# Software pipelining of the RMS-norm loops in the first mixer phase and at the end of the MoE phase, with a separate square output and a moved gain buffer

A Trainium2 kernel in raw Bass, reviewed for correctness before it was run.

## The reference

~~~python
import jax, jax.numpy as jnp
from jax import lax
import numpy as np
D_MODEL = 1024
BATCH = 1
SEQ = 1024
DEPTH = 2
CHUNK = 64
N_EVEN = (DEPTH + 1) // 2
N_ODD = DEPTH // 2
RMS_EPS = 1e-6
RWKV_WIDTH = D_MODEL // 2
RWKV_HEAD_DIM = 64
RWKV_HEADS = RWKV_WIDTH // RWKV_HEAD_DIM
RWKV_DECAY_RANK = 64
RWKV_A_RANK = 64
RWKV_GATE_RANK = 128
RWKV_COLS = 3 * RWKV_WIDTH + RWKV_DECAY_RANK + RWKV_A_RANK + RWKV_GATE_RANK
RWKV_GN_EPS = 64e-5
LRU_WIDTH = D_MODEL // 2
LRU_BLOCKS = 8
LRU_BLOCK_DIM = LRU_WIDTH // LRU_BLOCKS
CONV_WIDTH = 4
LRU_C = 8.0
LRU_COLS = 2 * LRU_WIDTH
AB_COLS = RWKV_COLS + LRU_COLS
AB_MIX_WIDTH = RWKV_WIDTH + LRU_WIDTH
HGRN_WIDTH = D_MODEL
HGRN_EXPAND = 128
HGRN_HEADS = HGRN_WIDTH // HGRN_EXPAND
HGRN_COLS = 4 * HGRN_WIDTH
N_GROUPS = 4
EXPERTS_PER_GROUP = 8
N_EXPERTS = N_GROUPS * EXPERTS_PER_GROUP
TOP_K = 2
EXPERT_FF = 512
ROUTE_BLOCK = 128
kernel_name = "hybrid_rwkv7_rglru_hgrn2_hmoe"
def rmsnorm(x, g):
    xf = x.astype(jnp.float32)
    y = xf * lax.rsqrt(jnp.mean(xf * xf, -1, keepdims=True) + RMS_EPS)
    return (y * g.astype(jnp.float32)).astype(x.dtype)
def token_shift(p, mu):
    prev = jnp.pad(p, ((0, 0), (1, 0), (0, 0)))[:, :-1]
    return p + (prev - p) * mu
def split_heads(t, heads):
    b, s, w = t.shape
    return t.reshape(b, s, heads, w // heads).astype(jnp.float32)
def rwkv7_recurrence(r, w, k, v, kk, a):
    b, _, h, n = r.shape
    def step(S, inp):
        r_t, w_t, k_t, v_t, kk_t, a_t = inp
        sa = jnp.einsum('bhvk,bhk->bhv', S, -kk_t)
        S = (S * w_t[:, :, None, :] + sa[..., None] * (kk_t * a_t)[:, :, None, :]
             + v_t[..., None] * k_t[:, :, None, :])
        return S, jnp.einsum('bhvk,bhk->bhv', S, r_t)
    xs = tuple(jnp.moveaxis(t, 1, 0) for t in (r, w, k, v, kk, a))
    _, y = lax.scan(step, jnp.zeros((b, h, n, n), jnp.float32), xs)
    return jnp.moveaxis(y, 0, 1)
def rwkv7_mixer(p, mu, w0, w2, a0, a2, g2, k_k, k_a, r_k, ln_w, ln_b):
    b, s, _ = p.shape
    p = token_shift(p, mu)
    idx = [RWKV_WIDTH, 2 * RWKV_WIDTH, 3 * RWKV_WIDTH,
           3 * RWKV_WIDTH + RWKV_DECAY_RANK, 3 * RWKV_WIDTH + RWKV_DECAY_RANK + RWKV_A_RANK]
    r, k, v, wl, al, gl = jnp.split(p, idx, axis=-1)
    w = -jax.nn.softplus(-(w0 + jnp.tanh(wl) @ w2)) - 0.5
    decay = jnp.exp(-jnp.exp(w.astype(jnp.float32)))
    a = jax.nn.sigmoid(a0 + al @ a2)
    g = jax.nn.sigmoid(gl) @ g2
    kk = split_heads(k * k_k, RWKV_HEADS)
    kk = kk / jnp.maximum(jnp.linalg.norm(kk, axis=-1, keepdims=True), 1e-12)
    k = k * (1.0 + (a - 1.0) * k_a)
    rh, kh, vh = (split_heads(t, RWKV_HEADS) for t in (r, k, v))
    y = rwkv7_recurrence(rh, split_heads(decay, RWKV_HEADS), kh, vh, kk,
                         split_heads(a, RWKV_HEADS))
    mean = jnp.mean(y, -1, keepdims=True)
    var = jnp.mean(jnp.square(y - mean), -1, keepdims=True)
    y = ((y - mean) * lax.rsqrt(var + RWKV_GN_EPS)).reshape(b, s, RWKV_WIDTH)
    y = y * ln_w + ln_b
    bonus = jnp.sum(rh * kh * r_k.astype(jnp.float32), -1, keepdims=True) * vh
    return ((y + bonus.reshape(b, s, RWKV_WIDTH)) * g).astype(p.dtype)
def rglru_mixer(p, conv_w, conv_b, w_a, b_a, w_x, b_x, lam):
    b, s, _ = p.shape
    gate, xb = jnp.split(p, [LRU_WIDTH], axis=-1)
    xc = lax.conv_general_dilated(xb, conv_w[:, None, :], window_strides=(1,),
                                  padding=[(CONV_WIDTH - 1, 0)],
                                  dimension_numbers=('NWC', 'WIO', 'NWC'),
                                  feature_group_count=LRU_WIDTH) + conv_b
    xg = xc.reshape(b, s, LRU_BLOCKS, LRU_BLOCK_DIM)
    r = jax.nn.sigmoid(jnp.einsum('btnd,nde->btne', xg, w_a).reshape(b, s, LRU_WIDTH) + b_a)
    i = jax.nn.sigmoid(jnp.einsum('btnd,nde->btne', xg, w_x).reshape(b, s, LRU_WIDTH) + b_x)
    log_a = -LRU_C * r.astype(jnp.float32) * jax.nn.softplus(-lam.astype(jnp.float32))
    a = jnp.exp(log_a)
    u = jnp.sqrt(-jnp.expm1(2.0 * log_a)) * i.astype(jnp.float32) * xc.astype(jnp.float32)
    def combine(c1, c2):
        return c1[0] * c2[0], c2[0] * c1[1] + c2[1]
    _, h = lax.associative_scan(combine, (a, u), axis=1)
    return (h * jax.nn.gelu(gate.astype(jnp.float32))).astype(p.dtype)
def gla_chunkwise(q, k, v, log_f):
    b, s, h, dk = q.shape
    dv = v.shape[-1]
    n_chunks = s // CHUNK
    def to_chunks(t):
        return t.reshape(b, n_chunks, CHUNK, h, t.shape[-1]).transpose(1, 0, 3, 2, 4)
    mask = jnp.tril(jnp.ones((CHUNK, CHUNK), dtype=bool))[:, :, None]
    def step(S, inp):
        q_c, k_c, v_c, lf_c = inp
        bc = jnp.cumsum(lf_c, axis=2)
        diff = bc[:, :, :, None, :] - bc[:, :, None, :, :]
        dec = jnp.exp(jnp.where(mask, diff, -jnp.inf))
        scores = jnp.einsum('bhtd,bhsd,bhtsd->bhts', q_c, k_c, dec)
        o = (jnp.einsum('bhts,bhsv->bhtv', scores, v_c)
             + jnp.einsum('bhtd,bhdv->bhtv', q_c * jnp.exp(bc), S))
        bl = bc[:, :, -1:, :]
        S = (jnp.exp(bl[:, :, 0, :])[..., None] * S
             + jnp.einsum('bhsd,bhsv->bhdv', k_c * jnp.exp(bl - bc), v_c))
        return S, o
    xs = tuple(to_chunks(t) for t in (q, k, v, log_f))
    _, o = lax.scan(step, jnp.zeros((b, h, dk, dv), jnp.float32), xs)
    return o.transpose(1, 0, 3, 2, 4).reshape(b, s, h, dv)
def hgrn2_mixer(hn, w_in, lower_bound, norm_w, w_out):
    b, s, _ = hn.shape
    q, f, i, g = jnp.split(hn @ w_in, 4, axis=-1)
    q = jax.nn.silu(q.astype(jnp.float32))
    fg = lower_bound + (1.0 - lower_bound) * jax.nn.sigmoid(f.astype(jnp.float32))
    k = 1.0 - fg
    log_f = jnp.log(fg)
    o = gla_chunkwise(split_heads(q, HGRN_HEADS), split_heads(k, HGRN_HEADS),
                      split_heads(i, HGRN_HEADS), split_heads(log_f, HGRN_HEADS))
    o = o * lax.rsqrt(jnp.mean(o * o, -1, keepdims=True) + RMS_EPS)
    o = o.reshape(b, s, HGRN_WIDTH) * norm_w * jax.nn.silu(g.astype(jnp.float32))
    return o.astype(hn.dtype) @ w_out
def hier_moe(hn, w_group, b_group, w_expert, b_expert, w_gate, w_up, w_down):
    b, s, d = hn.shape
    n_tok = b * s
    xf = hn.reshape(n_tok, d)
    g_logits = (xf @ w_group + b_group).astype(jnp.float32)
    g_sel = jnp.argmax(g_logits, -1)
    g_gate = jnp.take_along_axis(jax.nn.softmax(g_logits, -1), g_sel[:, None], 1)
    e_logits = (xf @ w_expert + b_expert).astype(jnp.float32).reshape(n_tok, N_GROUPS, EXPERTS_PER_GROUP)
    e_logits = jnp.take_along_axis(e_logits, g_sel[:, None, None], 1)[:, 0]
    top_v, top_i = lax.top_k(jax.nn.softmax(e_logits, -1), TOP_K)
    gates = (g_gate * top_v / jnp.sum(top_v, -1, keepdims=True)).reshape(-1)
    e_flat = (g_sel[:, None] * EXPERTS_PER_GROUP + top_i).reshape(-1).astype(jnp.int32)
    n_assign = n_tok * TOP_K
    tok = jnp.arange(n_assign, dtype=jnp.int32) // TOP_K
    order = jnp.argsort(e_flat)
    e_sorted = e_flat[order]
    counts = jnp.zeros((N_EXPERTS,), jnp.int32).at[e_flat].add(1)
    padded = (counts + ROUTE_BLOCK - 1) // ROUTE_BLOCK * ROUTE_BLOCK
    start = jnp.cumsum(counts) - counts
    pend = jnp.cumsum(padded)
    pstart = pend - padded
    dest = pstart[e_sorted] + jnp.arange(n_assign, dtype=jnp.int32) - start[e_sorted]
    n_blocks = (n_assign + ROUTE_BLOCK - 1) // ROUTE_BLOCK + N_EXPERTS
    n_rows = n_blocks * ROUTE_BLOCK
    row_tok = jnp.full((n_rows,), n_tok, jnp.int32).at[dest].set(tok[order])
    row_gate = jnp.zeros((n_rows,), hn.dtype).at[dest].set(gates[order].astype(hn.dtype))
    block_e = jnp.clip(jnp.searchsorted(pend, jnp.arange(n_blocks, dtype=jnp.int32) * ROUTE_BLOCK,
                                        side='right'), 0, N_EXPERTS - 1)
    x_pad = jnp.concatenate([xf, jnp.zeros((1, d), xf.dtype)], 0)
    xs = x_pad[row_tok].reshape(n_blocks, ROUTE_BLOCK, d)
    def expert_block(args):
        xb, e = args
        hid = jax.nn.silu(xb @ w_gate[e]) * (xb @ w_up[e])
        return hid @ w_down[e]
    ys = lax.map(expert_block, (xs, block_e)).reshape(n_rows, d)
    out = jax.ops.segment_sum(ys * row_gate[:, None], row_tok, num_segments=n_tok + 1)[:n_tok]
    return out.reshape(b, s, d)
def setup_inputs(seed: int = 0) -> dict:
    key = jax.random.key(seed)
    keys = iter(jax.random.split(key, 48))
    def nrm(shape, scale):
        return jax.random.normal(next(keys), shape, jnp.float32) * scale
    def gain(shape, base=1.0):
        return base + nrm(shape, 0.01)
    lam_u = jax.random.uniform(next(keys), (N_EVEN, LRU_WIDTH), jnp.float32, 0.9, 0.999)
    lam_a = lam_u ** (1.0 / LRU_C)
    return {
        "x": nrm((BATCH, SEQ, D_MODEL), 1.0),
        "norm_mix": gain((DEPTH, D_MODEL)),
        "norm_ffn": gain((DEPTH, D_MODEL)),
        "norm_final": gain((D_MODEL,)),
        "ab_w_in": nrm((N_EVEN, D_MODEL, AB_COLS), D_MODEL ** -0.5),
        "rw_mu": jax.random.uniform(next(keys), (N_EVEN, RWKV_COLS), jnp.float32),
        "rw_w0": jax.random.uniform(next(keys), (N_EVEN, RWKV_WIDTH), jnp.float32, -6.0, -0.5),
        "rw_w2": nrm((N_EVEN, RWKV_DECAY_RANK, RWKV_WIDTH), 0.5 * RWKV_DECAY_RANK ** -0.5),
        "rw_a0": nrm((N_EVEN, RWKV_WIDTH), 0.1),
        "rw_a2": nrm((N_EVEN, RWKV_A_RANK, RWKV_WIDTH), RWKV_A_RANK ** -0.5),
        "rw_g2": nrm((N_EVEN, RWKV_GATE_RANK, RWKV_WIDTH), RWKV_GATE_RANK ** -0.5),
        "rw_k_k": gain((N_EVEN, RWKV_WIDTH), 0.85),
        "rw_k_a": gain((N_EVEN, RWKV_WIDTH)),
        "rw_r_k": nrm((N_EVEN, RWKV_HEADS, RWKV_HEAD_DIM), 0.1),
        "rw_ln_w": gain((N_EVEN, RWKV_WIDTH)),
        "rw_ln_b": nrm((N_EVEN, RWKV_WIDTH), 0.01),
        "lru_conv_w": nrm((N_EVEN, CONV_WIDTH, LRU_WIDTH), CONV_WIDTH ** -0.5),
        "lru_conv_b": nrm((N_EVEN, LRU_WIDTH), 0.01),
        "lru_w_a": nrm((N_EVEN, LRU_BLOCKS, LRU_BLOCK_DIM, LRU_BLOCK_DIM), LRU_BLOCK_DIM ** -0.5),
        "lru_b_a": nrm((N_EVEN, LRU_WIDTH), 0.01),
        "lru_w_x": nrm((N_EVEN, LRU_BLOCKS, LRU_BLOCK_DIM, LRU_BLOCK_DIM), LRU_BLOCK_DIM ** -0.5),
        "lru_b_x": nrm((N_EVEN, LRU_WIDTH), 0.01),
        "lru_lambda": jnp.log(lam_a) - jnp.log1p(-lam_a),
        "ab_w_out": nrm((N_EVEN, AB_MIX_WIDTH, D_MODEL), AB_MIX_WIDTH ** -0.5),
        "c_w_in": nrm((N_ODD, D_MODEL, HGRN_COLS), D_MODEL ** -0.5),
        "c_lower_bound": nrm((DEPTH, HGRN_WIDTH), 0.1),
        "c_norm_w": gain((N_ODD, HGRN_WIDTH)),
        "c_w_out": nrm((N_ODD, HGRN_WIDTH, D_MODEL), HGRN_WIDTH ** -0.5),
        "moe_w_group": nrm((DEPTH, D_MODEL, N_GROUPS), D_MODEL ** -0.5),
        "moe_b_group": nrm((DEPTH, N_GROUPS), 0.01),
        "moe_w_expert": nrm((DEPTH, D_MODEL, N_EXPERTS), D_MODEL ** -0.5),
        "moe_b_expert": nrm((DEPTH, N_EXPERTS), 0.01),
        "moe_w_gate": nrm((DEPTH, N_EXPERTS, D_MODEL, EXPERT_FF), D_MODEL ** -0.5),
        "moe_w_up": nrm((DEPTH, N_EXPERTS, D_MODEL, EXPERT_FF), D_MODEL ** -0.5),
        "moe_w_down": nrm((DEPTH, N_EXPERTS, EXPERT_FF, D_MODEL), EXPERT_FF ** -0.5),
    }
def reference(x, norm_mix, norm_ffn, norm_final,
              ab_w_in, rw_mu, rw_w0, rw_w2, rw_a0, rw_a2, rw_g2, rw_k_k, rw_k_a, rw_r_k,
              rw_ln_w, rw_ln_b,
              lru_conv_w, lru_conv_b, lru_w_a, lru_b_a, lru_w_x, lru_b_x, lru_lambda, ab_w_out,
              c_w_in, c_lower_bound, c_norm_w, c_w_out,
              moe_w_group, moe_b_group, moe_w_expert, moe_b_expert, moe_w_gate, moe_w_up,
              moe_w_down):
    lbs = jnp.cumsum(jax.nn.softmax(c_lower_bound.astype(jnp.float32), axis=0), axis=0)
    lbs = lbs - lbs[0]
    for layer in range(DEPTH):
        j = layer // 2
        hn = rmsnorm(x, norm_mix[layer])
        if layer % 2 == 0:
            p = hn @ ab_w_in[j]
            ya = rwkv7_mixer(p[..., :RWKV_COLS], rw_mu[j], rw_w0[j], rw_w2[j], rw_a0[j],
                             rw_a2[j], rw_g2[j], rw_k_k[j], rw_k_a[j], rw_r_k[j],
                             rw_ln_w[j], rw_ln_b[j])
            yb = rglru_mixer(p[..., RWKV_COLS:], lru_conv_w[j], lru_conv_b[j], lru_w_a[j],
                             lru_b_a[j], lru_w_x[j], lru_b_x[j], lru_lambda[j])
            x = x + jnp.concatenate([ya, yb], axis=-1) @ ab_w_out[j]
        else:
            x = x + hgrn2_mixer(hn, c_w_in[j], lbs[layer], c_norm_w[j], c_w_out[j])
        hn = rmsnorm(x, norm_ffn[layer])
        x = x + hier_moe(hn, moe_w_group[layer], moe_b_group[layer], moe_w_expert[layer],
                         moe_b_expert[layer], moe_w_gate[layer], moe_w_up[layer],
                         moe_w_down[layer])
    return rmsnorm(x, norm_final)
_drawn_inputs = setup_inputs
def setup_inputs(seed=0):
    import zlib
    import numpy as np
    out = dict(_drawn_inputs(seed))
    spreads = {}
    factors = {'norm_final': 189.185,
     'rw_k_k': 29.867,
     'rw_ln_b': 8.538,
     'lru_b_a': 21.893,
     'lru_b_x': 14.764,
     'c_lower_bound': 3.902,
     'c_norm_w': 131.851,
     'rw_k_a': 3.501,
     'rw_ln_w': 9.886,
     'moe_b_group': 7.854,
     'moe_b_expert': 9.293,
     'norm_ffn': 3.007}
    for name, (base, spread) in spreads.items():
        noise = np.random.default_rng([zlib.crc32(name.encode()), seed]).standard_normal(out[name].shape)
        drawn = base * np.exp(spread * noise) if base else spread * noise
        out[name] = __import__('jax').numpy.asarray(drawn.astype(out[name].dtype))
    for name, factor in factors.items():
        out[name] = (out[name] * factor).astype(out[name].dtype)
    return out
~~~

## The kernel before

This version passed the check below.

Parts that the change does not touch are left out, as marked.

~~~python
from contextlib import ExitStack, contextmanager
import concourse.bass as bass
from concourse import mybir
F32 = mybir.dt.float32
F32R = mybir.dt.float32r
I32 = mybir.dt.int32
U32 = mybir.dt.uint32
ALU = mybir.AluOpType
ACT = mybir.ActivationFunctionType
AX = mybir.AxisListType
P = 128
D = 1024
S = 1024
KT = D // P
TT = S // P
HALF = 512
NH = S // HALF
EPS = 1e-6
W_RW = D // 2
NPAIR = W_RW // P
HD = 64
GN_EPS = 64e-5
AB_COLS = 3 * W_RW + 64 + 64 + 128 + D
AB_TILES = AB_COLS // P
T_R, T_GATE, T_K, T_V, T_WA, T_G, T_XB = 0, 4, 8, 12, 16, 17, 18
RW_TILES = AB_TILES - 8
NCH = S // HD
LEVELS = (1, 2, 4, 8, 16, 32)
HEADS = 8
HLEVELS = (64, 32, 16, 8, 4, 2, 1)
NG, EPG, NE, FF = 4, 8, 32, 512
NOV = 2 * S // P
NBLK = NE + NOV
BIG = 1.0e30
# ... lines 35 to 45 left out
def phase(nc, c):
    with ExitStack() as ctx:
        held, sems, tag = ExitStack(), [], nc.next_id()
        def sem(name, by_pool_dma=False):
            if by_pool_dma:
                return c.ctx.enter_context(nc.semaphore(f"{name}_{tag}"))
            s = held.enter_context(nc.semaphore(f"{name}_{tag}"))
            sems.append(s)
            return s
        def sb(name, shape, dt=F32):
            return ctx.enter_context(nc.sbuf_tensor(f"{name}_{tag}", shape, dt))
# ... lines 57 to 70 left out
def mix_in(nc, c, a, proj, h_T, h_low, b):
# ... lines 72 to 77 left out
    COLS = [18, 19, 12, 14, 15, 20, 21, 16, 17, *range(4, 8), 13, *range(0, 4), *range(8, 12)]
    SLOT = [T_XB, T_XB + 1, T_WA, T_GATE, T_GATE + 1, T_XB + 2, T_XB + 3, T_GATE + 2, T_GATE + 3,
            *range(T_K, T_K + 4), T_G, *range(T_R, T_R + 4), *range(T_V, T_V + 4)]
    N = len(COLS)
    WA, K0, G, R0, V0 = 2, 9, 13, 14, 18
    XB, GATE = (0, 1, 5, 6), (3, 4, 7, 8)
    mixes = [i for i in range(N) if COLS[i] < RW_TILES]
    mixed_by = {i: n + 1 for n, i in enumerate(mixes)}
    LAST_K = T_K + 3
    RATE = 0.6065306597126334
    with phase(nc, c) as (sem, sb):
# ... lines 89 to 127 left out
        with nc.Block() as block:
            @block.sync
            def _(sp):
# ... lines 131 to 135 left out
                for t in range(2):
                    sp.dma_start(c.res[:, t, :], x[t * P:(t + 1) * P, :]).then_inc(x_in[t], 16)
                sp.dma_start(gb, a["norm_mix"][0].partition_broadcast(P)).then_inc(gain_in, 16)
                for t in range(2, 4):
                    sp.dma_start(c.res[:, t, :], x[t * P:(t + 1) * P, :]).then_inc(x_in[t], 16)
                weights(0)
                for t in range(4, TT):
                    sp.dma_start(c.res[:, t, :], x[t * P:(t + 1) * P, :]).then_inc(x_in[t], 16)
                weights(1)
                w_a = a["lru_w_a"][0].rearrange("(j p) d e -> (p d) j e", p=2)
# ... lines 146 to 159 left out
            PARS = 16 * 16
# ... lines 161 to 192 left out
            MADE = 8
# ... lines 194 to 281 left out
            def _(act):
                def square(t):
                    act.wait_ge(x_in[t], 16)
                    act.activation(hn[:, t, :], c.res[:, t, :], ACT.Square, accum_out=ss[:, t:t + 1]).then_inc(squared, 1)
                def root(t):
                    act.wait_ge(var_ready, t + 1)
                    act.activation(std[:, t:t + 1], var[:, t:t + 1], ACT.Sqrt).then_inc(std_ready, 1)
# ... lines 289 to 349 left out
                def key_squares(j):
# ... lines 351 to 353 left out
                    act.wait_ge(kk_done, j + 1)
                    act.activation(B4[j], kk[:, j, :], ACT.Square).then_inc(kk_squared, 1)
                def key_factor(j):
                    act.wait_ge(kk_summed, j + 1)
# ... lines 358 to 364 left out
                    for j in js:
                        act.wait_ge(kk_log, j + 1)
                        act.activation(B4[j], B4[j], ACT.Exp, scale=-0.5).then_inc(kk_root, 1)
                def exps(js):
                    for j in js:
                        act.wait_ge(first_ready, j + 1)
                        act.activation(ab[:, j, :], ab[:, j, :], ACT.Exp, scale=-RATE).then_inc(b3_done, 1)
                    for j in js:
                        act.wait_ge(kk_done_v, j + 1)
                        act.activation(B4[j], B2[j], ACT.Exp, scale=RATE).then_inc(b4_done, 1)
                        act.wait_ge(b4_done, j + 1)
                        act.activation(B2[j], B2[j], ACT.Exp, scale=-RATE).then_inc(b2_done, 1)
                for t in range(TT):
                    square(t)
                    if t:
                        high(t - 1)
                    root(t)
                    if t == 3:
                        weight_high(0)
                    if t == 5:
                        weight_high(1)
                high(TT - 1)
                act.wait_ge(par_in, PARS)
                act.wait_ge(mu_made, 1)
                for i in range(N):
                    evac(i)
                    if i + 2 < N:
                        weight_high(i + 2)
                    if i == 0:
# ... lines 394 to 435 left out
            def _(dve):
                ch = Chain(dve, order)
                def mean_square(t):
                    dve.wait_ge(squared, t + 1)
                    dve.tensor_scalar(var[:, t:t + 1], ss[:, t:t + 1], 1.0 / D, EPS, ALU.mult, ALU.add).then_inc(var_ready, 1)
                def rows(t):
                    dve.wait_ge(std_ready, t + 1)
                    ch(dve.reciprocal(rstd[:, t:t + 1], std[:, t:t + 1]))
                    dve.scalar_tensor_tensor(out=hn[:, t, :], in0=c.res[:, t, :], scalar=rstd[:, t:t + 1], in1=gb,
                                             op0=ALU.mult, op1=ALU.mult).then_inc(hn_ready, 1)
                def low(t):
# ... lines 447 to 532 left out
                        ch(dve.tensor_tensor(bb[:, j, :], bb[:, j, :], kk[:, j, :], ALU.mult))
                    for j in js:
                        dve.wait_ge(b3_done, j + 1)
                        dve.scalar_tensor_tensor(out=ab[:, j, :], in0=kk[:, j, :], scalar=-1.0, in1=ab[:, j, :], op0=ALU.mult, op1=ALU.mult)
                        dve.wait_ge(b4_done, j + 1)
                        dve.tensor_tensor(bb[:, j, :], bb[:, j, :], B4[j], ALU.mult)
                        dve.tensor_tensor(k[:, j, :], k[:, j, :], B4[j], ALU.mult).then_inc(b4_used, 1)
                def queries(j):
                    dve.wait_ge(mixed, mixed_by[R0 + j])
                    dve.wait_ge(b2_done, j + 1)
                    dve.tensor_tensor(r[:, j, :], r[:, j, :], B2[j], ALU.mult).then_inc(done, 1)
                dve.wait_ge(gain_in, 16)
                for t in range(TT):
                    mean_square(t)
                    if t:
                        low(t - 1)
                    rows(t)
                    if t == 3:
                        weight_low(0)
                    if t == 5:
                        weight_low(1)
                low(TT - 1)
                dve.wait_ge(par_in, PARS)
                rates()
                dve.wait_ge(made, MADE)
                for i in range(N):
                    if i in mixed_by:
                        shift(i)
                    if i + 2 < N:
# ... lines 562 to 588 left out
def rwkv_chunks(nc, c, a, proj, b):
# ... lines 590 to 592 left out
    NI = 2 * NPAIR
    NTURN = NCH // 2
    NLV = len(LEVELS) - 1
    W = NPAIR * HD
    with phase(nc, c) as (sem, sb):
# ... lines 598 to 607 left out
        SS = sb("state", [P, 2, NPAIR, HD])
# ... lines 609 to 611 left out
        early = c.w_out_rows[:].rearrange("p k n -> p (k n)")
        at = 0
        def part(n):
            nonlocal at
            at += n
            return early[:, at - n:at]
        LO = part(NLV * NI * HD).rearrange("p (l i n) -> p l i n", l=NLV, i=NI)
        LT, MT = (part(4 * NI * HD).rearrange("p (f i m n) -> p f i m n", f=2, i=NI, m=2) for _ in range(2))
        X = part(2 * NI * HD).rearrange("p (f i n) -> p f i n", f=2, i=NI)
        LW = part(NI * HD).rearrange("p (i n) -> p i n", i=NI)
        tok = sb("row_major", [P, 3, 3, NI, HD])
        XT = sb("x_inv_t", [P, 3, NI, HD])
        MK, RB = sb("masked_k", [P, 2, 2, NI, HD]), sb("masked_rb", [P, 2, NI, HD])
        U, SA = (sb(n, [P, 2, NPAIR, HD]) for n in ("u_rows", "sa_rows"))
# ... lines 626 to 630 left out
        B_SUM, B_C, B_V, B_GATE = (0, 1, 2), (0, 1), (2, 3), (4, 5)
# ... lines 632 to 637 left out
        ROWS = ((k, 2, 2), (v, 0, 0), (bb, 1, 1))
# ... lines 639 to 646 left out
        with nc.Block() as block:
# ... lines 648 to 658 left out
            def _(pe):
# ... lines 660 to 684 left out
                def gates(u):
# ... lines 686 to 691 left out
                    pe.matmul(ps[:, B_GATE[u % 2], :], g2[:, j * P:(j + 1) * P], gl[:, half(u)], start=True, stop=True).then_inc(g_summed, 1)
                def rows(f, m):
                    src, bk, _ = ROWS[m]
                    if f:
# ... lines 696 to 761 left out
                def ds(f, ci):
# ... lines 763 to 768 left out
                    last.then_inc(ds_done, 1)
                def y_rows(f, ci):
                    pe.wait_ge(sa_copied, 2 * f + ci + 1)
                    for j in range(NPAIR):
# ... lines 773 to 867 left out
            def _(act):
# ... lines 869 to 895 left out
                def y_out(f, ci):
                    act.wait_ge(y_done, 2 * f + ci + 1)
                    act.copy(y[:, :, chunk(f, ci)], o_y.rearrange("p (j n) -> p j n", j=NPAIR)).then_inc(y_copied, 1)
                def square(u):
                    act.wait_ge(centred, u + 1)
                    if u >= 2:
                        act.wait_ge(var_summed, u - 1)
                    act.activation(sq[:, u % 2, :], ps[:, B_C[u % 2], :], ACT.Square).then_inc(squared, 1)
                def inverse_root(u):
                    act.wait_ge(var_summed, u + 1)
# ... lines 906 to 1067 left out
def moe(nc, c, a, layer, y, w_out, next_gain, fetch=None, early=False, split=None, h_high=None, h_low=None, next_w=None, out=None):
    gain = a["norm_ffn"][layer]
    last_norm = h_high is None
    w_gate, w_up, w_down = a["moe_w_gate"][layer], a["moe_w_up"][layer], a["moe_w_down"][layer]
    NL = NG + NE
    GU, DN = FF * KT // D, FF // P
    NPC = 2 * GU + DN
    KP = KT // GU
    FAR = 8192.0
    with phase(nc, c) as (sem, sb):
# ... lines 1078 to 1082 left out
        wo_high, wo_low, y_high, y_low, y_used, projected, added = (
            sem(n) for n in ("wo_high", "wo_low", "y_high", "y_low", "y_used", "projected", "added"))
        next_in, combined, next_squared, next_var, next_std, next_ready, next_turned, high_done, low_done, kept = (
            sem(n) for n in ("next_in", "combined", "next_squared", "next_var", "next_std", "next_ready", "next_turned",
                             "high_done", "low_done", "kept"))
        order, summed, group_shift, group_exp, pair_shift, pair_exp, picked, ranked, spread, placed, tables = (
# ... lines 1089 to 1101 left out
        def lay(first, *rest):
            for tensors in rest:
                with ExitStack() as under:
                    for name, dt, shape in tensors:
                        at[name] = under.enter_context(nc.sbuf_tensor(f"{name}_moe{layer}", shape, dt))[:]
            for name, dt, shape in first:
                at[name] = sb(name, shape, dt)[:]
        at = {}
        f32 = lambda name, *shape: (name, F32, [P, *shape])
        f32r = lambda name, *shape: (name, F32R, [P, *shape])
        lay([f32r("w_high", NPC, D), f32r("w_low", NPC, D)],
            [f32("y_in_place", KT, S), f32r("wo_high", KT, D), f32r("wo_low", KT, D)],
            [f32("w_high_first", NPC, D), f32("w_low_first", 2 * GU, D),
             f32("prod", TT, EPG, NG), *(f32(n, TT, EPG) for n in ("e_logits", "e_rest", "e_hot1", "e_hot2")),
             f32("sel", 2, NE, TT), f32("rank_sel", 2, NE, TT),
             *(f32(n, NE, TT) for n in ("sel_both", "counts", "rank", "far")), f32("cmp_blocks", NE, EPG),
             *(f32(n, NE) for n in ("n_blocks", "over", "over_end", "jump")), *(f32(n, 2 * TT) for n in ("row_f", "block_f", "pos_f")),
             f32("cmp_over", NOV, NE), f32("over_expert", NOV), f32("turns_cmp", NOV // 2), f32("turns_f", 1),
             *(f32(n, NBLK) for n in ("no_row", "place_f", "second"))],
            [f32("out_rows", TT, D)])
        lay([f32("w_raw", NPC, D)],
            [f32("raw_first", 2 * GU, D), f32("hn", 2, D), f32("h_T", 2, KT, P)])
        lay([f32r("x_high", 2, KT, P), f32r("x_low", 2, KT, P)],
            [f32("at_pos", 2 * TT, P), f32("reach", 2 * TT, NBLK + 1), f32("at_block", 2 * TT, NBLK)],
            [f32("next_rows", 2, D), f32("next_gain", D), *(f32(n, TT) for n in ("next_sums", "next_var", "next_std", "next_rstd"))])
        lay([f32("hidden", FF), f32r("hidden_high", DN, P), f32r("hidden_low", DN, P)],
            [f32("w_router", KT, NL), f32("b_router", NL), f32("tokens_before", P), f32("iota", P), f32("iota_128", EPG),
             f32("block_bounds", NBLK + 1), f32("expert_rows_at", NE), f32("restart", NE, TT), f32("place", 2, TT),
             *(f32(n, TT) for n in ("square_sums", "var", "std", "rstd")), f32("logits", TT, NL),
             *(f32(n, TT) for n in ("gmax", "gsum", "ggate", "m1", "m2", "rden", "first")),
             *(f32(n, TT, NG) for n in ("g_shift", "g_sel", "g_tmp"))])
        lay([f32("y_rows", D)], [f32("gain_rows", D)])
        lay([f32("x_rows", D)], [f32("row_scale", TT, P)])
        xg, scale_by = at["x_rows"], at["row_scale"]
        gate = sb("gate_of", [P, 2, TT])
        src_tok, dst_row = sb("token_of_row", [P, NBLK], I32), sb("place_of_row", [P, NBLK], I32)
        block_expert, n_turns = sb("block_expert", [P, NBLK], I32), sb("turns", [P, 2], I32)
        idx = sb("row_index", [P, 2], I32)
        raw, wh, wl, xh, xl = (at[n] for n in ("w_raw", "w_high", "w_low", "x_high", "x_low"))
        hid, hh, hl, yb = (at[n] for n in ("hidden", "hidden_high", "hidden_low", "y_rows"))
        wo_h, wo_l, hn, h_T, gb = (at[n] for n in ("wo_high", "wo_low", "hn", "h_T", "gain_rows"))
        w_rows = c.w_out_rows if early else raw
        if split is not None:
            wo_h, wo_l = split
        at_pos, reach, at_blk = at["at_pos"], at["reach"], at["at_block"]
        wr, bias, upper, it = (at[n] for n in ("w_router", "b_router", "tokens_before", "iota"))
        i128, bounds, e_rows, restart, place = (at[n] for n in ("iota_128", "block_bounds", "expert_rows_at", "restart", "place"))
        ss, var, std, rstd, lg = (at[n] for n in ("square_sums", "var", "std", "rstd", "logits"))
        col = {n: at[n] for n in ("gmax", "gsum", "ggate", "m1", "m2", "rden", "first")}
        gsh, gsel, gtmp = (at[n] for n in ("g_shift", "g_sel", "g_tmp"))
        prod, ex, ex2, oh1, oh2 = (at[n] for n in ("prod", "e_logits", "e_rest", "e_hot1", "e_hot2"))
        sel, both, incl, rank, far, rsel = (at[n] for n in ("sel", "sel_both", "counts", "rank", "far", "rank_sel"))
        cmp8, nblk, over, oend, jump = (at[n] for n in ("cmp_blocks", "n_blocks", "over", "over_end", "jump"))
        rowf, blkp1, pos = (at[n] for n in ("row_f", "block_f", "pos_f"))
        cmpo, ovf, tcmp, turnf = (at[n] for n in ("cmp_over", "over_expert", "turns_cmp", "turns_f"))
        none, dstf, second = (at[n] for n in ("no_row", "place_f", "second"))
        hn2, gb2, ss2, var2, std2, rstd2 = (at[n] for n in ("next_rows", "next_gain", "next_sums", "next_var", "next_std", "next_rstd"))
        if last_norm:
            hn2 = at["out_rows"]
        NB = TT if last_norm else 2
        summed_tiles = TT if last_norm else TT // 2
        def sum_bank(t):
            return 2 * (t % 4) if last_norm else 4 + 2 * (t % 2)
        B_P, B_TR, B_L, B_R, B_S, B_T = 0, 5, 4, 5, 6, 7
        B_X, B_G, B_U, B_H, B_Y = 0, 2, 3, 4, 6
        gate_up, down_p = range(2 * GU), range(2 * GU, NPC)
        N_MADE = 10
# ... lines 1169 to 1171 left out
        with nc.Block() as block:
            @block.sync
            def _(sp):
# ... lines 1175 to 1186 left out
                for k in range(KT):
                    if not early and split is None:
                        sp.dma_start(raw[:, k, :], w_out[k * P:(k + 1) * P, :]).then_inc(raw_in[k], 16)
                    if fetch is not None:
                        sp.dma_start(c.res[:, k, :], fetch[k * P:(k + 1) * P, :]).then_inc(res_in[k], 16)
                sp.dma_start(gb, gain.partition_broadcast(P)).then_inc(gain_in, 16)
                sp.dma_start(wr[:, :, 0:NG], a["moe_w_group"][layer].rearrange("(k p) g -> p k g", p=P)).then_inc(par_in, 16)
# ... lines 1194 to 1196 left out
                for t in range(TT):
                    sp.wait_ge(hn_ready, t + 1)
                    sp.dma_start(c.rows[t * P:(t + 1) * P, :], hn[:, t % 2, :]).then_inc(rows_in[t % 2], 16)
                    if split is None:
                        sp.wait_ge(wo_low, t + 1)
# ... lines 1202 to 1216 left out
                for _p in down_p:
                    split_done()
                if not last_norm:
                    sp.wait_ge(gate_up_dead, 1)
                    w_t = next_w.rearrange("(k p) m -> p k m", p=P)
# ... lines 1222 to 1224 left out
                for i in range(2 * TT):
# ... lines 1226 to 1229 left out
                    if i == 1:
                        sp.dma_start(gb2, next_gain.partition_broadcast(P)).then_inc(next_in, 16)
                for t in range(TT):
                    if last_norm:
                        sp.wait_ge(next_ready, t + 1)
                        sp.dma_start(out[t * P:(t + 1) * P, :], hn2[:, t % NB, :]).then_inc(rows_in[t % 2], 16)
                    else:
                        sp.wait_ge(combined, t + 1)
                        sp.dma_start(c.res_rows[t * P:(t + 1) * P, :], c.res[:, t, :]).then_inc(kept, 16)
                if last_norm:
                    for q in range(2):
# ... lines 1241 to 1244 left out
            def _(pool):
# ... lines 1246 to 1263 left out
                def gather(b, arrival):
                    take(pool, x_free)
                    pool.tensor_copy(idx[:, 0:1], src_tok[:, b]).then_inc(order_p, 1)
                    take(pool, order_p)
                    pool.indirect_dma_start(xg, None, c.rows, bass.IndirectOffsetOnAxis(ap=idx[:, 0:1], axis=0),
                                            bounds_check=S - 1, oob_is_err=False).then_inc(arrival, 16)
                def gathered(arrival, landed):
# ... lines 1271 to 1297 left out
            def _(act):
                def y_part(t):
                    if t >= 2:
                        act.wait_ge(y_used, t - 1)
                    act.copy(xh[:, t % 2], y[:, :, t * P:(t + 1) * P]).then_inc(y_high, 1)
                def square(t):
                    act.wait_ge(added, 2 * t + 2)
                    if t >= 2:
                        act.wait_ge(rows_in[t % 2], 16 * (t // 2))
                        act.wait_ge(turned, 2 * (t - 1))
                    act.activation(hn[:, t % 2, :], c.res[:, t, :], ACT.Square, accum_out=ss[:, t:t + 1]).then_inc(squared, 1)
                def root(t):
                    act.wait_ge(var_ready, t + 1)
                    act.activation(std[:, t:t + 1], var[:, t:t + 1], ACT.Sqrt).then_inc(std_ready, 1)
# ... lines 1312 to 1347 left out
                    silu()
                    if last:
                        take(act, w_free, 2 * GU)
                        act.sem_inc(gate_up_dead, 1)
                    else:
                        high(range(GU, 2 * GU))
                    high(down_p, fresh=first)
                    if not first:
                        y_out()
                    hidden_high()
                def next_square(t):
                    act.wait_ge(combined, t + 1)
                    if t >= 2 and not last_norm:
                        act.wait_ge(next_turned, t - 1)
                    act.activation(hn2[:, t % NB, :], c.res[:, t, :], ACT.Square, accum_out=ss2[:, t:t + 1]).then_inc(next_squared, 1)
                def next_root(t):
                    act.wait_ge(next_var, t + 1)
                    act.activation(std2[:, t:t + 1], var2[:, t:t + 1], ACT.Sqrt).then_inc(next_std, 1)
                def next_high(t):
                    act.wait_ge(next_turned, t + 1)
                    b = 2 * (t % 2)
                    act.copy(h_high[:, :, t * P:(t + 1) * P], ps[:, b:b + 2, :].rearrange("p b (k n) -> p (b k) n", k=4)).then_inc(high_done, 1)
                y_part(0)
                for k in range(KT if split is None else 0):
                    if early:
                        act.wait_ge(c.w_out_in[k], 16)
                    else:
# ... lines 1375 to 1377 left out
                for t in range(TT):
                    if t and t + 1 < TT:
                        y_part(t + 1)
                    if t:
                        turned_out(t - 1)
                    square(t)
                    root(t)
                turned_out(TT - 1)
                act.sem_inc(x_free, 1)
# ... lines 1387 to 1392 left out
                n = turns(act)
                x_high(0)
                step(0, first=True)
                with act.Fori(1, n):
                    step(1)
                    step(0)
                step(1, last=True)
                y_out()
                if not last_norm:
                    act.wait_ge(first_in, 64)
                for m in range(4 if not last_norm else 0):
                    act.copy(c.first_w[:, 0, m], c.first_raw[:, 1, m]).then_inc(first_high, 1)
                for t in range(TT):
                    next_square(t)
                    if t and not last_norm:
                        next_high(t - 1)
                    next_root(t)
                if not last_norm:
                    next_high(TT - 1)
            @block.tensor
            def _(pe):
                def project(t, h):
                    if h == 0:
                        pe.wait_ge(y_low, t + 1)
                    if t >= 2:
                        pe.wait_ge(added, 2 * (t - 2) + h + 1)
                    n = 0
                    for ys, wp, ready in ((xh, wo_h, wo_high), (xl, wo_h, None), (xh, wo_l, wo_low)):
                        for k in range(KT):
                            if t == 0 and h == 0 and ready is not None and split is None:
                                pe.wait_ge(ready, k + 1)
                            ins = pe.matmul(ps[:, B_P + 2 * (t % 2) + h, :], ys[:, t % 2, k, :], wp[:, k, h * HALF:(h + 1) * HALF],
# ... lines 1425 to 1427 left out
                def next_turn(t):
# ... lines 1429 to 1431 left out
                    for k in range(KT):
                        last = pe.transpose(ps[:, 2 * (t % 2) + k // 4, (k % 4) * P:(k % 4 + 1) * P], hn2[:, t % 2, k * P:(k + 1) * P],
                                            c.ident[:])
                    last.then_inc(next_turned, 1)
                def sum_rows(t):
                    if t == 0:
                        pe.wait_ge(scales, 1)
                    if t >= (4 if last_norm else 2):
                        pe.wait_ge(used, 2 * (t - (4 if last_norm else 2)) + 2)
                    take(pe, raw_in[2 * t % NPC], 16)
                    for h in range(2):
                        f = slice(h * HALF, (h + 1) * HALF)
                        pe.matmul(ps[:, sum_bank(t) + h, :], scale_by[:, t, :], raw[:, 2 * t % NPC, f], start=True, stop=False)
                        last = pe.matmul(ps[:, sum_bank(t) + h, :], c.ident[:], c.res[:, t, f], start=False, stop=True)
                    last.then_inc(mixed, 1)
                def turn_rows(t):
# ... lines 1448 to 1465 left out
                def turn_x(before=None):
                    take(pe, x_ready)
                    for k in range(KT):
                        last = pe.transpose(ps[:, B_X + k // 4, (k % 4) * P:(k % 4 + 1) * P],
                                            xg[:, (k // KP) * KP * P + k % KP:(k // KP + 1) * KP * P:KP], c.ident[:])
                        if k == 0 and before is not None:
                            last.then_inc(before, 1)
                    last.then_inc(x_turned, 1)
# ... lines 1474 to 1487 left out
                def turn_hidden(before=None):
                    take(pe, hid_ready)
                    for k in range(DN):
                        last = pe.transpose(ps[:, B_H, k * P:(k + 1) * P], hid[:, k * P:(k + 1) * P], c.ident[:])
                        if k == 0 and before is not None:
                            last.then_inc(before, 1)
                    last.then_inc(hid_turned, 1)
                def down(before=None):
                    take(pe, hh_ready)
                    take(pe, hl_ready)
                    for k in range(DN):
                        take(pe, w_ready)
                        p = 2 * GU + k
                        for h in range(2):
                            f = slice(h * HALF, (h + 1) * HALF)
                            last = triple(B_Y + h, hh[:, k, :], hl[:, k, :], wh[:, p, f], wl[:, p, f], k == 0, k == DN - 1,
                                          before if k == 0 and h == 0 else None)
                        last.then_inc(w_free, 1)
                def step(q, first=False, last=False):
# ... lines 1507 to 1568 left out
            def _(dve):
                ch = Chain(dve, order)
                def mean_square(t):
                    dve.wait_ge(squared, t + 1)
                    dve.tensor_scalar(var[:, t:t + 1], ss[:, t:t + 1], 1.0 / D, EPS, ALU.mult, ALU.add).then_inc(var_ready, 1)
# ... lines 1574 to 1578 left out
                def add(t, h):
# ... lines 1580 to 1583 left out
                    dve.tensor_tensor(r, r, ps[:, B_P + 2 * (t % 2) + h, :], ALU.add).then_inc(added, 1)
                def rows(t):
                    dve.wait_ge(std_ready, t + 1)
                    ch(dve.reciprocal(rstd[:, t:t + 1], std[:, t:t + 1]))
# ... lines 1588 to 1715 left out
                step(1, last=True)
                def combine(t):
                    if t < summed_tiles:
                        i, b = 2 * t + 1, sum_bank(t)
                        take(dve, raw_in[i % NPC], 16)
                        dve.wait_ge(mixed, t + 1)
                        dve.scalar_tensor_tensor(out=c.res[:, t, :], in0=raw[:, i % NPC, :], scalar=gate[:, 1, t:t + 1],
                                                 in1=ps[:, b:b + 2, :].rearrange("p b n -> p (b n)"), op0=ALU.mult, op1=ALU.add).then_inc(used, 2)
                        dve.wait_ge(used, 2 * t + 2)
                        dve.sem_inc(combined, 1)
                        return
                    for k in range(2):
                        i = 2 * t + k
                        take(dve, raw_in[i % NPC], 16)
                        if k:
                            dve.wait_ge(used, i)
                        last = dve.scalar_tensor_tensor(out=c.res[:, t, :], in0=raw[:, i % NPC, :], scalar=gate[:, k, t:t + 1],
                                                        in1=c.res[:, t, :], op0=ALU.mult, op1=ALU.add)
                        last.then_inc(used, 1)
                    dve.wait_ge(used, 2 * t + 2)
                    dve.sem_inc(combined, 1)
                dve.tensor_tensor(scale_by, bcast(c.ident[:], 1, TT), bcast(gate[:, 0, :], 2, P), ALU.mult).then_inc(scales, 1)
                def next_mean(t):
                    dve.wait_ge(next_squared, t + 1)
                    dve.tensor_scalar(var2[:, t:t + 1], ss2[:, t:t + 1], 1.0 / D, EPS, ALU.mult, ALU.add).then_inc(next_var, 1)
                def next_rows(t):
                    dve.wait_ge(next_std, t + 1)
                    ch(dve.reciprocal(rstd2[:, t:t + 1], std2[:, t:t + 1]))
                    dve.scalar_tensor_tensor(out=hn2[:, t % NB, :], in0=c.res[:, t, :], scalar=rstd2[:, t:t + 1], in1=gb2,
                                             op0=ALU.mult, op1=ALU.mult).then_inc(next_ready, 1)
                def next_low(t):
                    dve.wait_ge(high_done, t + 1)
                    b, tok = 2 * (t % 2), slice(t * P, (t + 1) * P)
                    dve.tensor_tensor(h_low[:, :, tok], ps[:, b:b + 2, :].rearrange("p b (k n) -> p (b k) n", k=4),
                                      h_high[:, :, tok].bitcast(F32), ALU.subtract).then_inc(low_done, 1)
                for m in range(4 if not last_norm else 0):
                    dve.wait_ge(first_high, m + 1)
                    dve.tensor_tensor(c.first_w[:, 1, m], c.first_raw[:, 1, m], c.first_w[:, 0, m].bitcast(F32),
                                      ALU.subtract).then_inc(first_low, 1)
                combine(0)
                dve.wait_ge(next_in, 16)
                for t in range(TT):
                    if t + 1 < TT:
                        combine(t + 1)
                    next_mean(t)
                    if t and not last_norm:
                        next_low(t - 1)
                    next_rows(t)
                if not last_norm:
                    next_low(TT - 1)
HGRN_ORDER = (1, 0, 2, 3)
def first_projection(pe, c, m, h, h_T, h_low):
    tok = slice(h * HALF, (h + 1) * HALF)
    parts = [(wx, hx, k) for k in range(KT) for wx, hx in ((0, h_T), (0, h_low), (1, h_T))]
    for n, (wx, hx, k) in enumerate(parts):
        last = pe.matmul(c.ps[:, m if h else 4 + m, :], c.first_w[:, wx, m, k, :], hx[:, k, tok], start=n == 0, stop=n == len(parts) - 1)
    return last
def hgrn(nc, c, w, lower_bound, norm_w, h_T, h_low, y_T, w_out):
    w_t = w.rearrange("(k p) m -> p k m", p=P)
    NL = len(HLEVELS)
    with phase(nc, c) as (sem, sb):
# ... lines 1777 to 1785 left out
        RING = 5
        with nc.sbuf_tensor("w_out_ring", [P, RING, D], F32) as ring:
# ... lines 1788 to 1792 left out
        Q, G, V, F = c.head_rows
        K, BC = sb("k", [P, S]), sb("cum_log_f", [P, S])
        E = sb("level_ops", [P, 4, S])
        KD, QE = sb("k_to_end", [P, S]), sb("q_from_start", [P, S])
        VR, KR = sb("v_rows", [P, TT, P]), sb("k_rows", [P, TT, P])
        SC = sb("scores_T", [P, TT, P])
        ST = sb("states", [P, TT, P])
# ... lines 1800 to 1825 left out
        with nc.Block() as block:
# ... lines 1827 to 1831 left out
            def _(sp):
                ORDER = HGRN_ORDER
# ... lines 1834 to 1957 left out
            def _(act):
# ... lines 1959 to 2005 left out
                def step(par, more, ahead=True):
# ... lines 2007 to 2039 left out
                    take(act, s["o_done"])
                    act.activation(KD[:], pair(ps[:, 4:6, :]), ACT.Square).then_inc(s["sq_ready"], 1)
                    if not more:
                        row_high(7)
# ... lines 2044 to 2214 left out
def trunk(nc, a, out):
    c = Chip()
    with ExitStack() as ctx:
        def sb(name, shape, dt=F32):
            return ctx.enter_context(nc.sbuf_tensor(name, shape, dt))
        c.ctx = ctx
        c.to_clear, c.used_before = [], ExitStack()
        with ExitStack() as under:
            c.head_rows = [under.enter_context(nc.sbuf_tensor(n, [P, 2, S], F32)) for n in ("q", "g", "v", "log_f")]
        c.res = sb("residual", [P, TT, D])
        c.res_rows = nc.dram_tensor("residual_rows", [S, D], F32).ap()
        c.ident = sb("ident", [P, P])
        c.ones = sb("ones", [P, P])
        c.ps = ctx.enter_context(nc.psum_tensor("ps", [P, 8, HALF], F32))
        c.rows = nc.dram_tensor("h_rows", [S, D], F32).ap()
        c.ys = nc.dram_tensor("expert_rows", [2 * S, D], F32).ap()
        c.first_done = ctx.enter_context(nc.semaphore("first_done"))
        c.w_out_in = [ctx.enter_context(nc.semaphore(f"w_out_in{k}")) for k in range(KT)]
        with nc.sbuf_tensor("below_w_out", [P, 3 * KT, D], F32), nc.sbuf_tensor("w_out_rows", [P, KT, D], F32) as c.w_out_rows:
            pass
        with nc.sbuf_tensor("proj", [P, AB_TILES, S], F32) as proj, nc.sbuf_tensor("head_ones", [P, P], F32) as c.head_ones, ExitStack() as mix:
            def mb(name, shape):
                return mix.enter_context(nc.sbuf_tensor(name, shape, F32))
# ... lines 2238 to 2245 left out
            with nc.sbuf_tensor("h_high", [P, KT, S], F32R) as h_T, nc.sbuf_tensor("h_low", [P, KT, S], F32R) as h_low:
                mix_in(nc, c, a, proj, h_T, h_low, b)
            rwkv_chunks(nc, c, a, proj, b)
        with ExitStack() as later:
            with nc.sbuf_tensor("first_w", [P, 2, 4, KT, P], F32R) as c.first_w:
                pass
            with nc.sbuf_tensor("first_raw", [P, 2, 4, KT, P], F32) as c.first_raw:
                pass
            y_T = later.enter_context(nc.sbuf_tensor("y_T", [P, KT, S], F32))
            h_T, h_low = (later.enter_context(nc.sbuf_tensor(n, [P, KT, S], F32R)) for n in ("h_high_1", "h_low_1"))
        moe(nc, c, a, 0, proj[:, 0:KT, :], a["ab_w_out"][0], a["norm_mix"][1], fetch=a["x"], early=True, h_high=h_T, h_low=h_low, next_w=a["c_w_in"][0])
        with nc.sbuf_tensor("hgrn_y_h", [P, 3 * KT, S], F32):
# ... lines 2258 to 2264 left out
_INS = ["x", "norm_mix", "norm_ffn", "norm_final", "ab_w_in", "rw_mu", "rw_w0", "rw_w2", "rw_a0", "rw_a2", "rw_g2",
# ... lines 2266 to 2268 left out
def kernel(**inputs):
# ... lines 2270 to 2274 left out
    for name in _INS:
# ... lines 2276 to 2279 left out
        aps[name] = nc.dram_tensor("in_" + name, v.shape, mybir.dt.from_np(v.dtype), kind="ExternalInput").ap()
    out = nc.dram_tensor("out_y", [S, D], F32, kind="ExternalOutput").ap()
# ... lines 2282 to 2286 left out
~~~

## The change

The RMS-norm loops are skewed so that the Scalar engine squares row tile t+1 before it takes the root for tile t. The Vector engine normalises tile t before it does the residual subtraction of tile t-1. In the MoE tail the squares go to a scratch row, `square_out`, instead of `hn2`, so squaring no longer waits for the transposes of an earlier tile. The gain row moves under `y_rows` to make room, and the wait that protects the `hn2` slots moves to `next_rows`.

~~~diff
--- before.py
+++ after.py
@@ -373,13 +373,15 @@
                         act.wait_ge(kk_done_v, j + 1)
                         act.activation(B4[j], B2[j], ACT.Exp, scale=RATE).then_inc(b4_done, 1)
                         act.wait_ge(b4_done, j + 1)
                         act.activation(B2[j], B2[j], ACT.Exp, scale=-RATE).then_inc(b2_done, 1)
+                square(0)
                 for t in range(TT):
-                    square(t)
+                    if t + 1 < TT:
+                        square(t + 1)
+                    root(t)
                     if t:
                         high(t - 1)
-                    root(t)
                     if t == 3:
                         weight_high(0)
                     if t == 5:
                         weight_high(1)
@@ -541,13 +543,15 @@
                     dve.wait_ge(mixed, mixed_by[R0 + j])
                     dve.wait_ge(b2_done, j + 1)
                     dve.tensor_tensor(r[:, j, :], r[:, j, :], B2[j], ALU.mult).then_inc(done, 1)
                 dve.wait_ge(gain_in, 16)
+                mean_square(0)
                 for t in range(TT):
-                    mean_square(t)
+                    rows(t)
+                    if t + 1 < TT:
+                        mean_square(t + 1)
                     if t:
                         low(t - 1)
-                    rows(t)
                     if t == 3:
                         weight_low(0)
                     if t == 5:
                         weight_low(1)
@@ -1122,16 +1126,16 @@
         lay([f32("w_raw", NPC, D)],
             [f32("raw_first", 2 * GU, D), f32("hn", 2, D), f32("h_T", 2, KT, P)])
         lay([f32r("x_high", 2, KT, P), f32r("x_low", 2, KT, P)],
             [f32("at_pos", 2 * TT, P), f32("reach", 2 * TT, NBLK + 1), f32("at_block", 2 * TT, NBLK)],
-            [f32("next_rows", 2, D), f32("next_gain", D), *(f32(n, TT) for n in ("next_sums", "next_var", "next_std", "next_rstd"))])
+            [f32("next_rows", 2, D), f32("square_out", D), *(f32(n, TT) for n in ("next_sums", "next_var", "next_std", "next_rstd"))])
         lay([f32("hidden", FF), f32r("hidden_high", DN, P), f32r("hidden_low", DN, P)],
             [f32("w_router", KT, NL), f32("b_router", NL), f32("tokens_before", P), f32("iota", P), f32("iota_128", EPG),
              f32("block_bounds", NBLK + 1), f32("expert_rows_at", NE), f32("restart", NE, TT), f32("place", 2, TT),
              *(f32(n, TT) for n in ("square_sums", "var", "std", "rstd")), f32("logits", TT, NL),
              *(f32(n, TT) for n in ("gmax", "gsum", "ggate", "m1", "m2", "rden", "first")),
              *(f32(n, TT, NG) for n in ("g_shift", "g_sel", "g_tmp"))])
-        lay([f32("y_rows", D)], [f32("gain_rows", D)])
+        lay([f32("y_rows", D)], [f32("gain_rows", D)], [f32("next_gain", D)])
         lay([f32("x_rows", D)], [f32("row_scale", TT, P)])
         xg, scale_by = at["x_rows"], at["row_scale"]
         gate = sb("gate_of", [P, 2, TT])
         src_tok, dst_row = sb("token_of_row", [P, NBLK], I32), sb("place_of_row", [P, NBLK], I32)
@@ -1356,11 +1360,9 @@
                         y_out()
                     hidden_high()
                 def next_square(t):
                     act.wait_ge(combined, t + 1)
-                    if t >= 2 and not last_norm:
-                        act.wait_ge(next_turned, t - 1)
-                    act.activation(hn2[:, t % NB, :], c.res[:, t, :], ACT.Square, accum_out=ss2[:, t:t + 1]).then_inc(next_squared, 1)
+                    act.activation(at["square_out"], c.res[:, t, :], ACT.Square, accum_out=ss2[:, t:t + 1]).then_inc(next_squared, 1)
                 def next_root(t):
                     act.wait_ge(next_var, t + 1)
                     act.activation(std2[:, t:t + 1], var2[:, t:t + 1], ACT.Sqrt).then_inc(next_std, 1)
                 def next_high(t):
@@ -1401,13 +1403,15 @@
                 if not last_norm:
                     act.wait_ge(first_in, 64)
                 for m in range(4 if not last_norm else 0):
                     act.copy(c.first_w[:, 0, m], c.first_raw[:, 1, m]).then_inc(first_high, 1)
+                next_square(0)
                 for t in range(TT):
-                    next_square(t)
+                    if t + 1 < TT:
+                        next_square(t + 1)
+                    next_root(t)
                     if t and not last_norm:
                         next_high(t - 1)
-                    next_root(t)
                 if not last_norm:
                     next_high(TT - 1)
             @block.tensor
             def _(pe):
@@ -1739,8 +1743,10 @@
                     dve.wait_ge(next_squared, t + 1)
                     dve.tensor_scalar(var2[:, t:t + 1], ss2[:, t:t + 1], 1.0 / D, EPS, ALU.mult, ALU.add).then_inc(next_var, 1)
                 def next_rows(t):
                     dve.wait_ge(next_std, t + 1)
+                    if t >= 2 and not last_norm:
+                        dve.wait_ge(next_turned, t - 1)
                     ch(dve.reciprocal(rstd2[:, t:t + 1], std2[:, t:t + 1]))
                     dve.scalar_tensor_tensor(out=hn2[:, t % NB, :], in0=c.res[:, t, :], scalar=rstd2[:, t:t + 1], in1=gb2,
                                              op0=ALU.mult, op1=ALU.mult).then_inc(next_ready, 1)
                 def next_low(t):
@@ -1753,15 +1759,18 @@
                     dve.tensor_tensor(c.first_w[:, 1, m], c.first_raw[:, 1, m], c.first_w[:, 0, m].bitcast(F32),
                                       ALU.subtract).then_inc(first_low, 1)
                 combine(0)
                 dve.wait_ge(next_in, 16)
+                combine(1)
+                next_mean(0)
                 for t in range(TT):
+                    next_rows(t)
+                    if t + 2 < TT:
+                        combine(t + 2)
                     if t + 1 < TT:
-                        combine(t + 1)
-                    next_mean(t)
+                        next_mean(t + 1)
                     if t and not last_norm:
                         next_low(t - 1)
-                    next_rows(t)
                 if not last_norm:
                     next_low(TT - 1)
 HGRN_ORDER = (1, 0, 2, 3)
 def first_projection(pe, c, m, h, h_T, h_low):
~~~

## The check

The check is the build for the chip, then a run in the instruction-level simulator with its race detector on. The run must end, and the outputs must be finite and agree with the reference within bounds. The ways it can end:

A. it passes
B. a data race: two accesses to the same memory (SBUF, PSUM or DRAM) that nothing orders, a PSUM bank conflict among them
C. a semaphore race: a wait that different increments can meet, or an increment or clear that is not ordered with a wait and can change what the wait sees
D. deadlock or hang: instructions wait on each other for ever, whether the build finds the cycle, the simulator stops, or the run times out
E. NaN or inf turns up in an output or on the way
F. wrong values: finite, but they differ from the reference by more than the check allows
G. a read of memory that was never written or still holds another tile's data, or an access out of bounds
H. the build refuses the kernel: no space, an operand or instruction that the hardware rules do not allow, or a check of the builder such as low-precision accumulation
I. the chip stops the program with an error

## The review, before the run

**`square_out`, the place of least trust.** Every `next_square(t)` now writes the same bytes, `at["square_out"]`. Before, it wrote `hn2[:, t % NB, :]`: two slots guarded by `next_turned`, or TT separate slots in the last layer.

The Scalar queue now runs `next_square(0)`, `next_square(1)`, `next_root(0)`, `next_square(2)`, `next_root(1)`, and so on. The only wait in `next_square(1)` is `act.wait_ge(combined, 2)`. That count comes from `combine(1)`, which the Vector engine runs before `next_mean(0)`, so it says nothing about `next_squared`.

For `next_square(2)`, the engine has seen `next_var >= 1`, so square 0 is finished. It has also seen `combined >= 3`. `combine(3-1)` is issued before `next_mean(1)`, so square 1 is not known to be finished. Each pair t, t+1 is therefore a write after write on one engine with no semaphore between the two.

The values are harmless, since nothing reads the row and only `ss2` matters. The queue is also FIFO. Whether the detector accepts program order here is the question. The kernel itself guards a milder same-engine case: after `act.activation(B4[j], B2[j], ...)` comes `act.wait_ge(b4_done, j + 1)` before `B2[j]` is overwritten. That wait protects only a write after a read on the Scalar engine. No visible passing code has two unguarded Scalar or Vector writes to the same bytes. The accumulating matmuls are the only such writes, and they belong to the Tensor engine.

**`square_out` against `x_low`.** `next_rows` is 2048 floats, so `square_out` covers `x_low[:, 0]`. The region needs 2048+1024+32 = 3104 of 4096 floats. The expert matmuls that read `x_low` precede the last `y_out` and `combined`. Safe.

**`next_gain` under `y_rows`.** Sizes match at D. SP loads it after the loads for i = 0 and 1 from `c.ys`. Any scatter may write any row tile of `c.ys`, so even the load for i = 0 must already follow all scatters, and those are the last readers of `yb`. The waits are in omitted lines, but the earlier version needed them too. The Vector engine still waits for `next_in`.

**`hn2` reuse.** `next_rows(t)` waits `next_turned >= t-1`, which is the transpose of t-2, the last reader of that slot. In the last layer there are TT slots.

**Deadlock in the MoE tail.**
- `next_rows(0)` needs `next_root(0)`, which follows `next_square(1)` and so needs `combined >= 2`. `combine(1)` is issued before it.
- In general the Scalar engine needs `combined >= t+2` before `next_root(t)`. `combine(t+1)` is issued in trip t-1, before `next_rows(t)`.
- `combine(3)` now precedes `next_low(0)` and needs `sum_rows(3)`. The old order already required `sum_rows(t+1)` before `next_turn(t)`, so `sum_rows(3)` precedes `next_turn(2)`, the first transpose to need `next_low(0)`.
- `sum_rows(3)` waits `used >= 4`, met by `combine(1)`. No cycle.

**PSUM.** `next_high(t)` may now overlap `next_low(t-1)`, but the bank pairs are `2 * (t % 2)` and differ. `next_low(t-2)` precedes `next_rows(t)`, so the pair is free before `next_turn(t)`. Sums use banks 4–7 in the first layer.

**First mixer.** `hn[:, t, :]` has a slot per tile. `rows(t)` follows `square(t)` through `squared`, `var_ready` and `std_ready`. `mean_square(t+1)` and `square(t+1)` touch other columns of `var` and `ss`. `low(t-2)` still precedes `rows(t)`, so two bank pairs suffice. The weight splits at t = 3 and t = 5 wait on no later tile.

**Numerics.** The arithmetic is unchanged. The reciprocal goes through `ch` before its use, and `combine` waits for `used` before `c.res` is read.

Everything except the shared scratch row is closed. The same-engine guard on `B2` suggests that program order alone is not accepted.

Chances: A 0.42, B 0.47, C 0.02, D 0.04, E 0.01, F 0.01, G 0.01, H 0.01, I 0.01.

Forecast: B

## The result

The version failed with a data race.

~~~text
RaceCondition: Single-core race (core 0)
WRITE(square_out_moe0) without proper synchronization with prior op WRITE(square_out_moe0) which is Activation instruction #871, but this WRITE is only synchronized with Activation instructions through #870.
Prior Instruction I-8539 : ACT Activation wait:S[combined_7419]>=1 out=[dt.float32@square_out_moe0_set:[[1024, 128], [1, 1024]], dt.float32@next_sums_moe0_set:[[8, 128], [1, 1]]] in=[dt.float32@residual_set:[[8192, 128], [1, 1024]], 0, 1, 0] func=ActivationFunctionType.Square  update:S[next_squared_7419]++1
Current Instruction I-8541 : ACT Activation wait:S[combined_7419]>=2 out=[dt.float32@square_out_moe0_set:[[1024, 128], [1, 1024]], dt.float32@next_sums_moe0_set+1:[[8, 128], [1, 1]]] in=[dt.float32@residual_set+1024:[[8192, 128], [1, 1024]], 0, 1, 0] func=ActivationFunctionType.Square  update:S[next_squared_7419]++1
~~~

## The repair

A later version passed the same check. Against the failing version:

~~~diff
--- before.py
+++ after.py
@@ -1355,18 +1355,20 @@
                         act.sem_inc(gate_up_dead, 1)
                     else:
                         high(range(GU, 2 * GU))
                     high(down_p, fresh=first)
                     if not first:
                         y_out()
                     hidden_high()
                 def next_square(t):
                     act.wait_ge(combined, t + 1)
+                    if t:
+                        act.wait_ge(next_squared, t)
                     act.activation(at["square_out"], c.res[:, t, :], ACT.Square, accum_out=ss2[:, t:t + 1]).then_inc(next_squared, 1)
                 def next_root(t):
                     act.wait_ge(next_var, t + 1)
                     act.activation(std2[:, t:t + 1], var2[:, t:t + 1], ACT.Sqrt).then_inc(next_std, 1)
                 def next_high(t):
                     act.wait_ge(next_turned, t + 1)
                     b = 2 * (t % 2)
                     act.copy(h_high[:, :, t * P:(t + 1) * P], ps[:, b:b + 2, :].rearrange("p b (k n) -> p (b k) n", k=4)).then_inc(high_done, 1)
                 y_part(0)
~~~

## Why

**The fault.** The change gave every square the same destination and put two squares next to each other. The destination is in `act.activation(at["square_out"], c.res[:, t, :], ACT.Square, accum_out=ss2[:, t:t + 1])`. The adjacency comes from `next_square(0)` before the loop and `next_square(t + 1)` as the first call inside it.

The only wait in the new `next_square` is `act.wait_ge(combined, t + 1)`. The tool's two instructions wait for `combined` at 1 and at 2, and their sums go to `next_sums_moe0_set` and `next_sums_moe0_set+1`. They are therefore t = 0 and t = 1 of the first MoE layer. Both write all 1024 columns of `square_out_moe0` on 128 partitions.

`combined` reaches 2 through `combine(1)`. The Vector engine issues `combine(0)`, the `next_in` wait and `combine(1)` before `next_mean(0)`, the first place where it waits for `next_squared`. So `combined >= 2` can hold while square 0 is still running.

The message says the second write is synchronised only through Activation #870, while the first is #871. A likely source for #870 is the last `first_high` copy, which precedes `next_square(0)` on the Scalar engine. The Vector engine waits for that copy before `combine(0)`. The numbering itself is not shown.

**Why the earlier version passed.** `next_root(t)` stood between `next_square(t)` and `next_square(t + 1)`. It waits for `next_var`, which the Vector engine raises only after `next_squared`. The old squares also used `hn2[:, t % NB, :]`, so adjacent tiles had different rows. The Vector engine already ran `combine(1)` before `next_mean(0)`, so the new Vector order did not open this gap.

**Later pairs.** By the code they look ordered. `combine(2)` follows `next_rows(0)`, which waits for `next_std >= 1`. That count comes from `next_root(0)`, which the Scalar engine issues after `next_square(1)`. If the completion of a later Scalar instruction covers earlier ones, as "through #870" suggests, square 2 is ordered after square 1, and the pattern repeats in each trip. The run stopped at the first pair, so this is not run. The second MoE layer has the same unguarded first pair, also not run.

**The repair.** One condition and one wait do it: `if t:` and `act.wait_ge(next_squared, t)`. Each square raises `next_squared` once, when it completes, and in the code shown only `next_square` raises it. A count of t before square t therefore means that squares 0 to t-1 have finished. The wait cannot deadlock, because it depends only on earlier work of the same engine.

This is a real ordering, so it cures the race by the tool's rule and does not merely hide it. It can cost some overlap, by the argument above only between the first two squares of a layer (not measured). A wait at t = 1 alone might be enough, by the argument above (not run).

**Not involved.** The repair leaves four things untouched, and the repaired version passes with them:
- the skew in the first mixer phase, where `hn[:, t, :]` has a row per tile;
- `next_gain` under `y_rows`;
- the `next_turned` wait moved into `next_rows`;
- the new order of `combine` and `next_mean`.

The evidence does not show what the failing version's outputs would have been.

## On a chip

Probably only the checker objects: in the code shown nothing reads `square_out`, and the sums that matter go to separate columns of `ss2`, so the order of the two writes cannot reach an output. The Trainium skill's PSUM page calls the ScalarE queue strict FIFO, but nothing shown measures two overlapping ScalarE writes to the same SBUF bytes.

## The review in hindsight

The forecast was right. The deciding step was to look for what `act.wait_ge(combined, t + 1)` proves, and to find that `combined >= 2` comes from `combine(1)`, ahead of `next_mean(0)`. The comparison with the guarded `B2` overwrite then tipped the choice towards a detector that does not accept program order alone.

One step went too far: "`combine(3-1)` is issued before `next_mean(1)`, so square 1 is not known to be finished. Each pair t, t+1 is therefore a write after write on one engine with no semaphore between the two." It looked only at the `next_squared` route. `combine(2)` also follows `next_rows(0)`, whose `dve.wait_ge(next_std, t + 1)` waits for `next_root(0)`, issued after `next_square(1)` on the Scalar engine. By the tool's "through" counting, the later pairs appear ordered and only the first pair is bare. Had the first pair been guarded, that argument would have predicted a race that the code does not clearly contain.

The 0.42 left on A reflects an open question about the detector's rule that the visible code could not fully settle.

## What to carry to other kernels

When a change sends a result that nobody reads to one shared scratch row, treat that row as a buffer: check that a second write to it on the Scalar engine follows a semaphore wait, direct or indirect, or an explicit drain, that proves the first has finished, because here the detector did not accept program order alone between two Scalar engine writes. When a loop is skewed, list the waits that used to stand between two successive trips and check whether the new prologue still has one between trips 0 and 1. Follow every semaphore back through the other engine, since an indirect wait may order the later trips and leave only the first pair open.
